# A change to a kernel

A Trainium2 kernel in raw Bass. Each change is traced through the code before it is run; then its result is given, and at the end why.

## The inputs

From the reference program:

~~~python
D_MODEL = 2048
BATCH = 1
SEQ = 256
DEPTH = 1
CHUNK = 64
Q_BLOCK = 128
MLA_HEADS = 8
MLA_Q_LORA = 512
MLA_KV_LORA = 256
MLA_NOPE = 128
MLA_ROPE = 64
MLA_V = 128
ROPE_THETA = 10000.0
FOX_HEADS = 8
FOX_HEAD_DIM = 128
D_FF = 4 * D_MODEL
EPS = 1e-6
OFF_CQ = 0
OFF_CKV = OFF_CQ + MLA_Q_LORA
OFF_KR = OFF_CKV + MLA_KV_LORA
OFF_FQ = OFF_KR + MLA_ROPE
OFF_FK = OFF_FQ + FOX_HEADS * FOX_HEAD_DIM
OFF_FV = OFF_FK + FOX_HEADS * FOX_HEAD_DIM
OFF_FF = OFF_FV + FOX_HEADS * FOX_HEAD_DIM
OFF_G = OFF_FF + FOX_HEADS
D_IN = OFF_G + 2 * D_MODEL
kernel_name = "hybrid_mla_fox_gated_block"
_drawn_inputs = setup_inputs
def setup_inputs(seed: int = 0) -> dict:
    key = jax.random.key(seed)
    ks = jax.random.split(key, 20)
    f32 = jnp.float32
    def w(k, shape, fan_in):
        return jax.random.normal(k, shape, f32) * (fan_in ** -0.5)
    def gain(k, shape):
        return 1.0 + 0.02 * jax.random.normal(k, shape, f32)
    return {
        "x": jax.random.normal(ks[0], (BATCH, SEQ, D_MODEL), f32),
        "attn_norm": gain(ks[1], (DEPTH, D_MODEL)),
        "w_in": w(ks[2], (DEPTH, D_MODEL, D_IN), D_MODEL),
        "fox_f_bias": jax.random.uniform(ks[3], (DEPTH, FOX_HEADS), f32, 1.0, 6.0),
        "q_norm": gain(ks[4], (DEPTH, MLA_Q_LORA)),
        "w_uq": w(ks[5], (DEPTH, MLA_Q_LORA, MLA_HEADS * (MLA_NOPE + MLA_ROPE)), MLA_Q_LORA),
        "kv_norm": gain(ks[6], (DEPTH, MLA_KV_LORA)),
        "w_ukv": w(ks[7], (DEPTH, MLA_KV_LORA, MLA_HEADS * (MLA_NOPE + MLA_V)), MLA_KV_LORA),
        "w_mla_branch": w(ks[8], (DEPTH, MLA_HEADS * MLA_V, D_MODEL), MLA_HEADS * MLA_V),
        "w_fox_branch": w(ks[9], (DEPTH, FOX_HEADS * FOX_HEAD_DIM, D_MODEL), FOX_HEADS * FOX_HEAD_DIM),
        "w_out": w(ks[10], (DEPTH, D_MODEL, D_MODEL), D_MODEL),
        "mlp_norm": gain(ks[11], (DEPTH, D_MODEL)),
        "w_up": w(ks[12], (DEPTH, D_MODEL, D_FF), D_MODEL),
        "w_down": w(ks[13], (DEPTH, D_FF, D_MODEL), D_FF),
        "final_norm": gain(ks[14], (D_MODEL,)),
    }
def setup_inputs(seed=0):
    import zlib
    import numpy as np
    out = dict(_drawn_inputs(seed))
    spreads = {}
    factors = {'attn_norm': 8.0, 'q_norm': 8.0, 'kv_norm': 8.0, 'mlp_norm': 9.471, 'final_norm': 7.739}
    for name, (base, spread) in spreads.items():
        noise = np.random.default_rng([zlib.crc32(name.encode()), seed]).standard_normal(out[name].shape)
        drawn = base * np.exp(spread * noise) if base else spread * noise
        out[name] = __import__('jax').numpy.asarray(drawn.astype(out[name].dtype))
    for name, factor in factors.items():
        out[name] = (out[name] * factor).astype(out[name].dtype)
    return out
~~~

## The kernel

This version passes the check below. Parts that the changes do not touch are left out, as marked.

~~~python
import math
from contextlib import ExitStack
import numpy as np
import concourse.bass as bass
from concourse import mybir
F32 = mybir.dt.float32
F32R = mybir.dt.float32r
ALU = mybir.AluOpType
ACT = mybir.ActivationFunctionType
AX = mybir.AxisListType
P = 128
D = 2048
T = 256
TB = T // P
CHUNK = 64
HEADS = 8
DH = 128
ROPE = 64
# ... lines 19 to 22 left out
KT = D // P
# ... lines 24 to 31 left out
SLABS, COLS = 4, 256
# ... lines 33 to 36 left out
FOX_SCALE = 1.0 / math.sqrt(DH)
MLA_SCALE = 1.0 / math.sqrt(DH + ROPE)
MASKED = -3.0e38
FF = ROPE
class Stage:
    def __init__(self, name, groups, units):
        self.name, self.groups, self.units = name, groups, units
        self.g0 = self.u0 = 0
# ... lines 45 to 61 left out
    for part in range(MLP_PARTS):
# ... lines 63 to 66 left out
        s.g0, s.u0 = g, u
# ... lines 68 to 70 left out
STAGES, N_GROUPS, N_UNITS = make_stages()
S = {s.name: s for s in STAGES}
assert N_UNITS % RING == 0
def make_due():
    due = [[] for _ in range(N_UNITS)]
    for s in STAGES:
        lead = RING if s.units > 1 else RING - 1
        for g in range(s.groups):
            last = s.u0 + (g // 2 if s.units == 0.5 else (g + 1) * s.units - 1)
            due[min(last + lead, N_UNITS - 1)].append((s, g))
    return due
DUE = make_due()
C_IDENT = 0
C_MASK_FOX = C_IDENT + P
# ... lines 85 to 92 stand in the diff
C_EPS = C_RIGHT_N + HEADS
C_COUNT = C_EPS + 1
G_ATTN = 0
G_Q = G_ATTN + KT
# ... lines 97 to 100 left out
G_COUNT = G_FBIAS + 1
def constants():
# ... lines 103 to 110 left out
    half = ROPE // 2
    inv = np.float32(1.0) / np.power(np.float32(ROPE_THETA),
                                     np.arange(0, ROPE, 2, dtype=np.float32) / np.float32(ROPE))
# ... lines 114 to 120 stand in the diff
        c[copy(n), C_LEFT + (0 if n >= 2 else 1)] = 1.0
        if n < 2:
            c[copy(n), C_RIGHT_M:C_RIGHT_M + HEADS] = -np.eye(HEADS)
# ... lines 124 to 127 left out
def program(nc, stream, x_t, consts, gains, out_t):
    sbuf0 = (nc.sbuf_base + 511) // 512 * 512
    kib = 1024
    def at(name, offset, *shape, dt=F32):
        return nc.alloc_sbuf_tensor_at(name, [P, *shape], dt, offset=sbuf0 + offset)
    raw = at("raw", 0, RING, SLABS, COLS)
    hl = at("hl", 16 * kib, RING, SLABS, 2, COLS, dt=F32R)
    H = 48 * kib
    o_fox = at("o_fox", H, HEADS, 2, T, dt=F32R)
    resid = at("resid", H, KT, T)
    o = H + 16 * kib
    cst = at("cst", o, C_COUNT)
    gain = at("gain", o + 8 * kib, G_COUNT)
# ... lines 141 to 150 stand in the diff
    x_hl = at("x_hl", A, KT, 2, T, dt=F32R)
    qn = at("qn", A, HEADS, T)
    kn = at("kn", A + 8 * kib, HEADS, T)
    v_mla = at("v_mla", A + 16 * kib, TB, HEADS * DH)
    qr = at("qr", A + 24 * kib, HEADS // 2, T)
    m_hl = at("m_hl", A, KT, 2, T, dt=F32R)
    B = A + 32 * kib
    fq = at("fq", B, HEADS, T)
    fk = at("fk", B + 8 * kib, HEADS, T)
    v_fox = at("v_fox", B + 16 * kib, TB, HEADS * DH)
    cq_hl = at("cq_hl", B + 24 * kib, KQ, 2, T, dt=F32R)
    o_mla = at("o_mla", B, HEADS, 2, T, dt=F32R)
# ... lines 163 to 169 stand in the diff
    gate = at("gate", C, 2 * KT, T)
    cq_z = at("cq_z", C, KQ, T)
# ... lines 172 to 178 left out
    ff_a = at("ff_a", C + 20 * kib, T)
    ff_b = at("ff_b", C + 21 * kib, T)
    ff_c = at("ff_c", C + 22 * kib, T)
    ff_hi = at("ff_hi", C + 23 * kib, T, dt=F32R)
    final_gain = at("final_gain", C, KT, T)
    final = at("final", C + 16 * kib, KT, T)
    hn_hl = at("hn_hl", C, KT, 2, T, dt=F32R)
    E = C + 32 * kib
    ckv_hl = at("ckv_hl", E, KKV, 2, T, dt=F32R)
    k_rope = at("k_rope", E + 4 * kib, 2, T)
# ... lines 189 to 195 stand in the diff
    ctx = ExitStack()
    with ctx:
        sem = lambda name: ctx.enter_context(nc.semaphore(name))
        bank = ctx.enter_context(nc.psum_tensor("bank", [P, 8, 512], F32))
# ... lines 200 to 202 left out
        halves_used = sem("halves_used")
        group_low = sem("group_low")
        group_out = sem("group_out")
        consts_in = sem("consts_in")
        gains_in = sem("gains_in")
# ... lines 208 to 214 stand in the diff
        tree = sem("tree")
# ... lines 216 to 229 stand in the diff
        bias_ready = sem("bias_ready")
        scored = sem("scored")
# ... lines 232 to 238 left out
        o_split = sem("o_split")
        gate_done = sem("gate_done")
        full_ready = sem("full_ready")
        full_hi = sem("full_hi")
        full_split = sem("full_split")
        relu_ready = sem("relu_ready")
        resid_done = sem("resid_done")
        resid_squared = sem("resid_squared")
        resid_summed = sem("resid_summed")
# ... lines 248 to 252 left out
        vec_step = sem("vec_step")
# ... lines 254 to 256 left out
        FULL0 = {"y_mla": 0}
        for i in range(MLP_PARTS):
            FULL0[f"up{i}"] = S["y_mla"].groups + i * FF_GROUPS
        X_NORM, Q_NORM, KV_NORM, MLP_NORM, LAST_NORM = range(5)
        NORMED0 = {Q_NORM: 0, KV_NORM: KQ // 2}
# ... lines 262 to 267 stand in the diff
                    body(g, g)
                return
            if (last - first) % 2:
                body(first, first)
                first += 1
# ... lines 273 to 275 left out
            elif last > first:
                with eng.Fori(0, (last - first) // 2) as i:
                    body(i * 2 + first, first)
                    body(i * 2 + (first + 1), first + 1)
        def slots_of(stage, g, j):
            if stage.units == 0.5:
                return [(stage.u0 + g // 2, (stage.u0 + j // 2) % RING)]
            n = stage.units
# ... lines 284 to 290 stand in the diff
                    if stage.units == 0.5 and j % 2:
                        return
# ... lines 293 to 296 left out
                first = LOOP_FROM.get(stage.name, 0)
# ... lines 298 to 301 left out
                if stage.name in ("cq", "fq", "y_fox"):
                    first = stage.groups
                last = stage.groups - (2 if stage is STAGES[-1] else 0)
                for g in range(min(first, stage.groups)):
                    turn(g, g)
                if first < last:
                    run(eng, stage, first, last, turn)
                    first = last
# ... lines 310 to 316 stand in the diff
        @block.sync
        def _(sp):
            for n in range(RING):
                sp.dma_start(x_in[:, 4 * n:4 * n + 4], x_t[:, 4 * n:4 * n + 4]).then_inc(x_loaded[n], 16)
                sp.dma_start(raw[:, n], stream[n]).then_inc(unit_loaded[n], 16)
            with sp.Fori(1, N_UNITS // RING) as turn:
                for k in range(RING):
                    sp.wait_ge(unit_split, turn * RING + (k + 1 - RING))
                    sp.dma_start(raw[:, k], stream[bass.ds(turn * RING + k, 1)].rearrange("a p s c -> p (a s) c"))\
                      .then_inc(unit_loaded[k], 16)
            for i in range(KT // 2):
                sp.wait_ge(final_done, i + 1)
                sp.dma_start(out_t[:, 2 * i:2 * i + 2], final[:, 2 * i:2 * i + 2]).then_inc(stored, 16)
# ... lines 330 to 342 stand in the diff
            nc.gpsimd.memset(right[:].bitcast(F32), 0.0).then_inc(zeroed, 1)
            for g in range(2):
                pool.wait_ge(qr_swapped, g + 1)
                table = lambda c: cst[:, c:c + T].unsqueeze(1).broadcast_to([P, 2, T])
                nc.gpsimd.tensor_tensor(qr_swap[:, g], qr_swap[:, g], table(C_SIN), ALU.mult).then_inc(pool_step, 1)
                nc.gpsimd.tensor_tensor(qr_z[:, g], qr_z[:, g], table(C_COS), ALU.mult).then_inc(pool_step, 1)
# ... lines 349 to 371 stand in the diff
                    pe.wait_ge(unit_split, n + 1)
                    slabs = range(SLABS)
                    if stage.units == 0.5:
                        slabs = range(2 * (j % 2), 2 * (j % 2) + 2)
                    if ready is not None:
                        ready(ui)
                    for s in slabs:
                        for sub in range(2 if narrow else 1):
                            x = moving(k)
                            first, end = k == 0, k == k_tiles - 1
                            for b in range(1 if narrow else 2):
                                ps = bank[:, b0 + b]
                                at_ = P * (sub if narrow else b)
                                if values:
# ... lines 386 to 388 left out
                                    last = nc.tensor.matmul(ps[:, T:], x[:, 1, tok], hl[:, slot, s, 0],
                                                            start=False, stop=end)
                                else:
                                    nc.tensor.matmul(ps, hl[:, slot, s, 0, at_:at_ + P],
                                                     x.rearrange("p h t -> p (h t)"), start=first, stop=False)
                                    last = nc.tensor.matmul(ps[:, T:], hl[:, slot, s, 1, at_:at_ + P], x[:, 0],
                                                            start=False, stop=end)
                            k += 1
                        if s % 2:
                            last.then_inc(halves_used, 1)
                assert k == k_tiles
            def x_ready(ui):
                pe.wait_ge(x_split, ui + 1)
            def x_ready_then_sum(ui):
# ... lines 403 to 412 stand in the diff
                    group(stage, g, j, lambda k: tile[:, k], k_tiles, **kw)
                run(pe, stage, first, last, body)
            def scores(i, branch):
                done = i + 4 * (branch == "mla")
                if done:
                    pe.wait_ge(max_ready, done)
# ... lines 419 to 422 left out
                for hh in range(2):
                    h = 2 * i + hh
                    for qs, ks, c0 in ((slice(0, P), slice(0, P), 0), (slice(P, T), slice(0, T), P)):
                        dst = bank[:, 4 + hh, c0:c0 + ks.stop]
# ... lines 427 to 467 left out
            plain(S["cq"], x_hl, KT, last=1, ready=x_ready)
            plain(S["cq"], x_hl, KT, first=1, ready=x_ready_then_sum)
            plain(S["ckv"], x_hl, KT)
# ... lines 471 to 483 stand in the diff
            attend(S["gates"], x_hl, KT, "fox")
            plain(S["gates"], x_hl, KT, first=8)
            pe.wait_ge(norm_split, KQ + KKV)
            plain(S["uq_nope"], cq_hl, KQ)
# ... lines 488 to 494 stand in the diff
                pe.wait_ge(o_split, HEADS // 2 + 2 * (ui + 1))
            plain(S["y_mla"], o_mla, HEADS, ready=mla_ready)
            def merged_ready(ui):
                pe.wait_ge(full_split, 2 * (ui + 1))
            plain(S["w_out"], m_hl, KT, ready=merged_ready)
            for i in range(MLP_PARTS):
# ... lines 501 to 513 stand in the diff
                act.wait_ge(unit_loaded[slot], (n - slot) * (16 // RING) + 16)
                if not isinstance(n, int) or n >= RING:
                    units_free(n)
                nc.scalar.activation(hl[:, slot, :, 0], raw[:, slot], ACT.Copy).then_inc(unit_hi, 1)
            def units_free(n):
                act.wait_ge(halves_used, n * 2 - 2 * (RING - 1))
            def low_half(stage, g, j):
                b0 = pair_of(stage, j)
                act.wait_ge(halves_used, halves_until(stage, g))
                if stage.g0 + j >= 2:
                    act.wait_ge(group_out, g + (stage.g0 - 1))
                scale = {"fq": FOX_SCALE, "uq_nope": MLA_SCALE, "uq_rope": MLA_SCALE}.get(stage.name, 1.0)
                n = 1 if stage.name == "krff" else 2
                nc.scalar.activation(part[:, (stage.g0 + j) % 2, 0:n], bank[:, b0:b0 + n, T:], ACT.Copy,
# ... lines 528 to 534 stand in the diff
                nc.scalar.activation(sq[:], resid[:, bass.ds(2 * g, 2)], ACT.Square).then_inc(resid_squared, 1)
            def resid_gain(g, dst, gcol, done):
                for b in range(2):
                    nc.scalar.activation(dst(bass.ds(2 * g + b, 1)), resid[:, bass.ds(2 * g + b, 1)], ACT.Copy,
                                         scale=gain[:, bass.ds(2 * g + (gcol + b), 1)]).then_inc(done, 1)
            def norm_his(norm, kt, src, dst, gcol):
                for k in range(kt):
                    if k % 2 == 0:
                        act.wait_ge(normed, NORMED0[norm] + k // 2 + 1)
                    nc.scalar.activation(dst[:, k, 0], src[:, k], ACT.Copy,
                                         scale=gain[:, gcol + k:gcol + k + 1]).then_inc(norm_hi, 1)
# ... lines 546 to 560 left out
            def out_hi(i):
                dst = o_fox if i < 4 else o_mla
                act.wait_ge(mixed, i + 1)
                h = 2 * (i % 4)
                nc.scalar.activation(dst[:, h:h + 2, 0], bank[:, 6].rearrange("p (h t) -> p h t", h=2),
                                     ACT.Copy).then_inc(o_hi, 1)
            def attention_step(step, pair0):
                if step == -1:
                    exps(pair0)
                elif step % 2 == 0:
                    prob_t_copy(pair0 + step // 2)
                    if step < 6:
# ... lines 573 to 593 stand in the diff
                if name == "cq" and g == 0:
                    act.wait_ge(consts_in, 16)
                    root(X_NORM, 4, D)
                low_half(stage, g, j)
                if name == "ckv":
                    act.wait_ge(scaled, S["krff"].g0)
                    nc.scalar.activation(cq_sq[:], cq_z[:], ACT.Square).then_inc(squares_ready, 1)
                    nc.scalar.activation(ckv_sq[:], ckv_z[:], ACT.Square).then_inc(squares_ready, 1)
                elif name == "fq" and g == 0:
                    root(Q_NORM, 4, Q_LORA)
# ... lines 604 to 616 stand in the diff
                    attention_step(g, 0)
                elif name == "gates":
                    act.wait_ge(scaled, g + stage.g0)
# ... lines 620 to 622 left out
                elif name == "uq_nope" and g == 0:
                    act.wait_ge(scaled, S["gates"].g0 + S["gates"].groups)
                    sigmoids(S["gates"].groups - 1)
                elif name == "ukv_v" and g == stage.groups - 1:
                    attention_step(-1, 4)
# ... lines 628 to 643 stand in the diff
        @block.vector
        def _(dve):
            steps = [0]
            def then_wait(ins):
                steps[0] += 1
                ins.then_inc(vec_step, 1)
                dve.wait_ge(vec_step, steps[0])
            def unit_to_lo(n, slot):
                dve.wait_ge(unit_hi, n + 1)
                nc.vector.tensor_tensor(hl[:, slot, :, 1], raw[:, slot], hl[:, slot, :, 0].bitcast(F32),
                                        ALU.subtract).then_inc(unit_split, 1)
            def high_half(stage, g, j):
# ... lines 656 to 668 stand in the diff
                final_dst = dst
                if name in FROM_X:
                    dst = total
                if name in ("fq", "uq_nope", "uq_rope"):
                    scale = FOX_SCALE if name == "fq" else MLA_SCALE
                    ins = nc.vector.scalar_tensor_tensor(dst, high, scale, low, ALU.mult, ALU.add)
                else:
                    ins = nc.vector.tensor_tensor(dst, high, low, ALU.add)
                ins.then_inc(group_out, 1)
                if name not in FROM_X:
                    return
                summed(stage, g)
# ... lines 681 to 687 stand in the diff
                    ins = nc.vector.tensor_tensor(final_dst, total, rstd_both(X_NORM), ALU.mult)
                ins.then_inc(scaled, 1)
                dve.wait_ge(scaled, g + (stage.g0 + 1))
            def rstd_both(norm):
# ... lines 692 to 703 stand in the diff
                dve.wait_ge(normed, NORMED0[norm] + kt // 2)
                for k in range(kt):
                    dve.wait_ge(norm_hi, SPLIT0[norm] + k + 1)
                    nc.vector.scalar_tensor_tensor(dst[:, k, 1], tmp[:, k], gain[:, gcol + k:gcol + k + 1],
                                                   dst[:, k, 0].bitcast(F32), ALU.mult,
                                                   ALU.subtract).then_inc(norm_split, 1)
            def sum_resid_squares(stage, g, i):
                n = g + (RESID0[stage.name] - (i * S["down0"].groups) + 1)
                dve.wait_ge(resid_squared, n)
                nc.vector.tensor_tensor(sq_sum[:, i], sq_sum[:, i], sq[:], ALU.add).then_inc(resid_summed, 1)
                dve.wait_ge(resid_summed, n)
            def swap_halves(dst, z, rows):
                for q in range(0, rows, 32):
                    ins = nc.vector.tensor_copy(dst[q:q + 32], z[q ^ 32:(q ^ 32) + 32])
                return ins
            def rotate_keys():
                r = slice(0, ROPE)
                then_wait(swap_halves(kr_swap, kr_z, ROPE))
                then_wait(nc.vector.tensor_tensor(kr_swap[r], kr_swap[r], cst[r, C_SIN:C_SIN + T], ALU.mult))
                then_wait(nc.vector.tensor_tensor(kr_z[r], kr_z[r], cst[r, C_COS:C_COS + T], ALU.mult))
                then_wait(nc.vector.tensor_tensor(k_rope[r, 0], kr_z[r], kr_swap[r], ALU.add))
                nc.vector.tensor_copy(k_rope[ROPE:, 1], k_rope[r, 0]).then_inc(rope_ready, 1)
            def forget_logits():
                f = slice(FF, P)
                then_wait(nc.vector.tensor_scalar(ff_a[f], kr_z[f], gain[f, G_FBIAS:G_FBIAS + 1], None, ALU.add))
                then_wait(nc.vector.scalar_tensor_tensor(ff_b[f], ff_a[f], -1.0, ff_a[f], ALU.mult, ALU.max))
                nc.vector.tensor_scalar(ff_a[f], ff_a[f], 0.0, None, ALU.min).then_inc(ff_abs, 1)
                dve.wait_ge(ff_abs, 1)
            def forget_sums():
# ... lines 733 to 739 stand in the diff
                nc.vector.tensor_tensor(ff_b[f], ff_c[f], hi, ALU.subtract)
                then_wait(nc.vector.tensor_scalar(ff_a[f], hi, cst[f, C_PART:C_PART + 1], None, ALU.mult))
                then_wait(nc.vector.scalar_tensor_tensor(ff_c[f], ff_b[f], cst[f, C_PART + 1:C_PART + 2], ff_a[f],
                                                         ALU.mult, ALU.add))
                then_wait(nc.vector.tensor_scalar(left[f], ff_c[f], cst[f, C_LEFT:C_LEFT + 1],
                                                  cst[f, C_LEFT + 1:C_LEFT + 2], ALU.mult, ALU.add))
            def bias_factor(i):
# ... lines 747 to 749 left out
                for hh in range(2):
                    h = 2 * i + hh
                    ins = nc.vector.tensor_scalar(right[f, hh], ff_c[f], cst[f, C_RIGHT_M + h:C_RIGHT_M + h + 1],
# ... lines 753 to 775 left out
            def out_lo(i):
                dst = o_fox if i < 4 else o_mla
                dve.wait_ge(o_hi, i + 1)
                h = 2 * (i % 4)
                nc.vector.tensor_tensor(dst[:, h:h + 2, 1], bank[:, 6].rearrange("p (h t) -> p h t", h=2),
                                        dst[:, h:h + 2, 0].bitcast(F32), ALU.subtract).then_inc(o_split, 1)
            def attention_step(step, pair0):
# ... lines 783 to 785 left out
                elif step % 2 == 0:
                    if step < 6:
                        maxima(pair0 + step // 2 + 1)
# ... lines 789 to 815 stand in the diff
                nc.vector.tensor_tensor(resid[:, two], resid[:, two], zsum[:], ALU.add).then_inc(resid_done, 1)
                dve.wait_ge(resid_done, g + (RESID0[stage.name] + 1))
                if stage.name == "w_out":
                    for b in range(2):
                        one = bass.ds(2 * g + b, 1)
                        dve.wait_ge(resid_hi, g * 2 + (b + 1))
                        ins = nc.vector.scalar_tensor_tensor(
                            hn_hl[:, one, 1], resid[:, one], gain[:, bass.ds(2 * g + (G_MLP + b), 1)],
                            hn_hl[:, one, 0].bitcast(F32), ALU.mult, ALU.subtract)
                    ins.then_inc(resid_split, 1)
# ... lines 826 to 844 stand in the diff
                    nc.vector.tensor_tensor(x_sq[:, k - 1], x_sq[:, k - 1], x_sq[:, k], ALU.add).then_inc(tree, 1)
                    if k == 3:
                        dve.wait_ge(tree, 2)
                        nc.vector.tensor_tensor(x_sq[:, 0], x_sq[:, 0], x_sq[:, 2],
                                                ALU.add).then_inc(squares_ready, 1)
            def take(stage, g, j):
# ... lines 851 to 873 stand in the diff
                    attention_step(-1, 0)
                elif name == "gates" and j < 8:
                    attention_step(g, 0)
                elif name == "uq_rope":
                    swap_queries(g)
# ... lines 879 to 899 stand in the diff
    at = [0]
    def columns(w, k_first=0, k_count=None):
        k_count = w.shape[0] // P if k_count is None else k_count
        w = w[k_first * P:(k_first + k_count) * P]
        groups = w.shape[1] // COLS
# ... lines 905 to 919 left out
    for first in (OFF_FQ, OFF_FK, OFF_FV):
# ... lines 921 to 959 left out
~~~

## The check

Each version is built for the chip and then run in the instruction-level simulator with its race detector on. The run must end, and the outputs must be finite and agree with the reference within bounds. A version can fail by a data race, a semaphore race, a deadlock, NaN or inf, wrong values, a read of memory that it has not written, or a refusal by the build. The simulator fills memory that was never written with NaN and refuses most reads of bytes that still belong to an earlier tile.

## Change 1, to the kernel above

~~~diff
--- before.py
+++ after.py
@@ -85,8 +85,8 @@
 C_MASK_MLA = C_MASK_FOX + 3 * P
 C_COS = C_MASK_MLA + 3 * P
 C_SIN = C_COS + T
-C_ONES = C_SIN + T
-C_PART = C_ONES + T
+C_ONE = C_SIN + T
+C_PART = C_ONE + 1
 C_LEFT = C_PART + 2
 C_RIGHT_M = C_LEFT + 2
 C_RIGHT_N = C_RIGHT_M + HEADS
@@ -114,7 +114,7 @@
     angle = (inv[p % half][:, None] * np.arange(T, dtype=np.float32)[None, :]).astype(np.float32)
     c[:, C_COS:C_COS + T] = np.cos(angle)
     c[:, C_SIN:C_SIN + T] = np.where(p % ROPE < half, -1.0, 1.0)[:, None] * np.sin(angle)
-    c[:, C_ONES:C_ONES + T] = 1.0
+    c[:, C_ONE] = 1.0
     copy = lambda n: slice(FF + n * HEADS, FF + (n + 1) * HEADS)
     for n in range(4):
         c[copy(n), C_PART + n % 2] = 1.0
@@ -141,10 +141,10 @@
     cols = at("cols", o + 8 * kib + 512, 4, 4)
     part = at("part", o + 9 * kib, 2, 2, T)
     zsum = at("zsum", o + 13 * kib, 2, T)
-    std = at("std", o + 15 * kib, 2, T)
+    pair_sum = at("pair_sum", o + 13 * kib, 2, 2, T)
     prob = at("prob", o + 19 * kib, 2, 3, P)
     prob_t = at("prob_t", o + 22 * kib, 2, 3, P)
-    full = at("full", o + 19 * kib, 2, T)
+    full = at("full", o + 19 * kib, 2, 2, T)
     relu = at("relu", o + 17 * kib, 2, T)
     assert C_COUNT * 4 <= 8 * kib and G_COUNT * 4 <= 512
     A = o + 25 * kib
@@ -163,7 +163,6 @@
     qr_z = at("qr_z", B + 16 * kib, 2, 2, T)
     qr_swap = at("qr_swap", B + 20 * kib, 2, 2, T)
     x_sq = at("x_sq", B, 4, 4, T)
-    x_gain = at("x_gain", B + 16 * kib, KT, T)
     u_hl = at("u_hl", A, D_FF // P // MLP_PARTS, 2, T, dt=F32R)
     C = B + 32 * kib
     x_in = at("x_in", C, KT, T)
@@ -189,7 +188,8 @@
     left = at("left", E + 6 * kib, T, dt=F32R)
     right = at("right", E + 7 * kib, 2, T, dt=F32R)
     rstd = at("rstd", E + 9 * kib, 5, T)
-    rstd_col = at("rstd_col", E + 14 * kib, TB)
+    std_col = at("std_col", E + 14 * kib, 5, TB)
+    rstd_col = at("rstd_col", E + 14 * kib + 64, 5, TB)
     sq = at("sq", E + 15 * kib, 2, T)
     sq_sum = at("sq_sum", E + 17 * kib, 2, 2, T)
     assert sbuf0 + E + 21 * kib <= nc.sbuf_usable_end, (sbuf0 + E + 21 * kib, nc.sbuf_usable_end)
@@ -208,7 +208,6 @@
         x_loaded = [sem(f"x_loaded{i}") for i in range(4)]
         resid_in = sem("resid_in")
         zeroed = sem("zeroed")
-        x_gained = sem("x_gained")
         x_hi = sem("x_hi")
         x_split = sem("x_split")
         x_squared = sem("x_squared")
@@ -216,14 +215,15 @@
         squares_ready = sem("squares_ready")
         squares_summed = sem("squares_summed")
         std_done = sem("std_done")
+        rstd_col_done = sem("rstd_col_done")
+        rstd_spread = sem("rstd_spread")
         rstd_ready = sem("rstd_ready")
-        rstd_turned = sem("rstd_turned")
         scaled = sem("scaled")
         normed = sem("normed")
         norm_hi = sem("norm_hi")
         norm_split = sem("norm_split")
         rope_ready = sem("rope_ready")
-        weighted = sem("weighted")
+        pair_used = sem("pair_used")
         ff_exp = sem("ff_exp")
         ff_ln = sem("ff_ln")
         ff_abs = sem("ff_abs")
@@ -262,6 +262,7 @@
         SPLIT0 = {Q_NORM: 0, KV_NORM: KQ}
         RESID0 = {"w_out": 0, "down0": S["w_out"].groups, "down1": 2 * S["w_out"].groups}
         FROM_X = ("cq", "ckv", "krff", "fq", "fk", "fv", "gates")
+        SHORT0, SHORT_GROUPS = S["uq_nope"].g0, S["y_fox"].g0 - S["uq_nope"].g0
         def run(eng, stage, first, last, body):
             if 2 * stage.units % RING:
                 for g in range(first, last):
@@ -284,7 +285,7 @@
             return [(g * n + (stage.u0 + k), (stage.u0 + j * n + k) % RING) for k in range(n)]
         def unit_index(stage, g, k):
             return stage.u0 + g // 2 if stage.units == 0.5 else stage.u0 + g * stage.units + k
-        LOOP_FROM = {"fk": 2, "gates": 10, "up0": 2}
+        LOOP_FROM = {"fk": 2, "gates": 10, "y_mla": 3, "up0": 2}
         def walk(eng, split, take):
             for stage in STAGES:
                 def turn(g, j, stage=stage):
@@ -310,7 +311,19 @@
                 for g in range(first, stage.groups):
                     turn(g, g)
         def pair_of(stage, j):
+            n = stage.g0 + j - SHORT0
+            if 0 <= n < SHORT_GROUPS:
+                return 2 * (n % 4)
             return 2 * ((stage.g0 + j) % 2)
+        assert pair_of(S['ukv_v'], 0) == 4
+        def wait_for_banks(pe, stage, g, j):
+            n = stage.g0 + j - SHORT0
+            if 2 <= n < 4:
+                pe.wait_ge(o_split, HEADS // 2)
+            elif 4 <= n < SHORT_GROUPS:
+                pe.wait_ge(group_out, g + (stage.g0 - 3))
+            elif stage.g0 + j >= 2:
+                pe.wait_ge(group_out, g + (stage.g0 - 1))
         def halves_until(stage, g):
             halves = int(2 * stage.units)
             return g * halves + (int(2 * stage.u0) + halves)
@@ -330,13 +343,8 @@
             sp.wait_ge(stored, 16 * (KT // 2))
         @block.gpsimd
         def _(pool):
+            pool.wait_ge(x_loaded[2], 16)
             pool.dma_start(cst[:], consts).then_inc(consts_in, 16)
-            pool.wait_ge(gains_in, 16)
-            for i in range(4):
-                q = slice(4 * i, 4 * i + 4)
-                pool.wait_ge(x_loaded[i], 16)
-                g4 = gain[:, G_ATTN + 4 * i:G_ATTN + 4 * i + 4].unsqueeze(2).broadcast_to([P, 4, T])
-                nc.gpsimd.tensor_tensor(x_gain[:, q], x_in[:, q], g4, ALU.mult).then_inc(x_gained, 1)
             nc.gpsimd.memset(sq_sum[:], 0.0).then_inc(zeroed, 1)
             nc.gpsimd.memset(k_rope[:], 0.0).then_inc(zeroed, 1)
             nc.gpsimd.memset(left[:].bitcast(F32), 0.0).then_inc(zeroed, 1)
@@ -349,23 +357,48 @@
                 pool.wait_ge(pool_step, 2 * (g + 1))
                 nc.gpsimd.tensor_tensor(qr[:, 2 * g:2 * g + 2], qr_z[:, g], qr_swap[:, g],
                                         ALU.add).then_inc(rope_ready, 1)
+            pool.wait_ge(gate_done, S["gates"].groups)
+            for g in range(S["y_fox"].groups):
+                gs = slice(KT + 2 * g, KT + 2 * g + 2)
+                pool.wait_ge(group_out, S["y_fox"].g0 + g + 1)
+                nc.gpsimd.tensor_tensor(gate[:, gs], gate[:, gs], pair_sum[:, g % 2], ALU.mult).then_inc(pair_used, 1)
             pool.wait_ge(halves_used, halves_until(S["y_fox"], S["y_fox"].groups - 1))
             pool.dma_start(resid[:], x_t).then_inc(resid_in, 16)
+            done = S["y_fox"].groups
+            pool.wait_ge(pair_used, done)
+            for g in range(S["y_mla"].groups):
+                pool.wait_ge(group_out, S["y_mla"].g0 + g + 1)
+                gs = slice(2 * g, 2 * g + 2)
+                nc.gpsimd.tensor_tensor(gate[:, gs], gate[:, gs], pair_sum[:, g % 2], ALU.mult).then_inc(pair_used, 1)
+                pool.wait_ge(pair_used, done + g + 1)
+                if g >= 2:
+                    pool.wait_ge(full_split, g - 1)
+                nc.gpsimd.tensor_tensor(full[:, g % 2], gate[:, gs], gate[:, KT + 2 * g:KT + 2 * g + 2],
+                                        ALU.add).then_inc(full_ready, 1)
         @block.tensor
         def _(pe):
             def norm_sum(norm, b, tiles):
-                if norm in (MLP_NORM, LAST_NORM):
-                    pe.wait_ge(resid_summed, (norm - MLP_NORM + 1) * S["w_out"].groups)
-                else:
+                if norm == MLP_NORM:
+                    pe.wait_ge(resid_summed, S["w_out"].groups)
+                elif norm != LAST_NORM:
                     pe.wait_ge(squares_ready, norm + 1)
-                for i, tile in enumerate(tiles):
-                    last = nc.tensor.matmul(bank[:, b, 0:T], cst[:, C_ONES:C_ONES + P], tile,
-                                            start=i == 0, stop=i == len(tiles) - 1)
+                for tb in range(TB):
+                    for i, tile in enumerate(tiles):
+                        if norm == LAST_NORM and tb == 0 and i in (0, 2):
+                            pe.wait_ge(resid_summed, 2 * S["w_out"].groups - 1 + i // 2)
+                        last = nc.tensor.matmul(bank[:, b, T + tb:T + tb + 1], tile[:, tb * P:tb * P + P],
+                                                cst[:, C_ONE:C_ONE + 1], start=i == 0, stop=i == len(tiles) - 1)
                 last.then_inc(squares_summed, 1)
+            def spread(norm, b):
+                pe.wait_ge(rstd_col_done, norm + 1)
+                for tb in range(TB):
+                    last = nc.tensor.matmul(bank[:, b, tb * P:tb * P + P],
+                                            rstd_col[:, norm, tb:tb + 1].broadcast_to([P, P]),
+                                            cst[:, C_IDENT:C_IDENT + P], start=True, stop=True)
+                last.then_inc(rstd_spread, 1)
             def group(stage, g, j, moving, k_tiles, values=False, narrow=False, ready=None):
                 b0 = pair_of(stage, j)
-                if stage.g0 + j >= 2:
-                    pe.wait_ge(group_out, g + (stage.g0 - 1))
+                wait_for_banks(pe, stage, g, j)
                 k = 0
                 units = slots_of(stage, g, j)
                 for ui, (n, slot) in enumerate(units):
@@ -403,10 +436,19 @@
                 if ui == 2:
                     pe.wait_ge(consts_in, 16)
                     norm_sum(X_NORM, 4, [x_sq[:, 0, k] for k in range(4)])
+                elif ui == 3:
+                    spread(X_NORM, 4)
+            def spread_q_kv(ui):
+                if ui == 3:
+                    spread(Q_NORM, 4)
+                    spread(KV_NORM, 5)
             def resid_ready(ui):
                 pe.wait_ge(resid_split, 2 * (ui + 1))
                 if ui == 3:
                     norm_sum(MLP_NORM, 4, [sq_sum[:, 0, k] for k in range(2)])
+            def spread_mlp(ui):
+                if ui == 3:
+                    spread(MLP_NORM, 4)
             def plain(stage, tile, k_tiles, first=0, last=None, **kw):
                 last = stage.groups if last is None else last
                 def body(g, j):
@@ -471,13 +513,10 @@
             plain(S["krff"], x_hl, KT, narrow=True)
             plain(S["fq"], x_hl, KT, last=1)
             pe.wait_ge(rstd_ready, X_NORM + 1)
-            for tb in range(TB):
-                last = nc.tensor.transpose(bank[:, 7, tb * P:tb * P + P], rstd[:, X_NORM, tb * P:tb * P + P],
-                                           cst[:, C_IDENT:C_IDENT + P])
-            last.then_inc(rstd_turned, 1)
             norm_sum(Q_NORM, 4, [cq_sq[:, k] for k in range(KQ)])
             norm_sum(KV_NORM, 5, [ckv_sq[:, k] for k in range(KKV)])
-            plain(S["fq"], x_hl, KT, first=1)
+            plain(S["fq"], x_hl, KT, first=1, last=2, ready=spread_q_kv)
+            plain(S["fq"], x_hl, KT, first=2)
             plain(S["fk"], x_hl, KT)
             plain(S["fv"], x_hl, KT, values=True)
             pe.wait_ge(scaled, S["fk"].g0 + S["fk"].groups)
@@ -488,7 +527,7 @@
             plain(S["uq_rope"], cq_hl, KQ)
             plain(S["ukv_k"], ckv_hl, KKV)
             plain(S["ukv_v"], ckv_hl, KKV, values=True)
-            pe.wait_ge(group_out, S["ukv_k"].g0 + S["ukv_k"].groups)
+            pe.wait_ge(group_out, S["ukv_v"].g0 + 1)
             pe.wait_ge(o_split, HEADS // 2)
             attend(S["y_fox"], o_fox, HEADS, "mla")
             def mla_ready(ui):
@@ -501,13 +540,15 @@
                 up = S[f"up{i}"]
                 if i == 0:
                     plain(up, hn_hl, KT, last=1, ready=resid_ready)
-                    plain(up, hn_hl, KT, first=1)
+                    plain(up, hn_hl, KT, first=1, last=2, ready=spread_mlp)
+                    plain(up, hn_hl, KT, first=2)
                 else:
                     plain(up, hn_hl, KT)
                 def hidden_ready(ui, base=FULL0[f"up{i}"]):
                     pe.wait_ge(full_split, base + 2 * (ui + 1))
                 plain(S[f"down{i}"], u_hl, D_FF // P // MLP_PARTS, ready=hidden_ready)
-            norm_sum(LAST_NORM, 4, [sq_sum[:, 1, k] for k in range(2)])
+            norm_sum(LAST_NORM, 4, [sq_sum[:, 1, k] for k in range(2)] + [sq[:, k] for k in range(2)])
+            spread(LAST_NORM, 5)
         @block.scalar
         def _(act):
             def unit_to_hi(n, slot):
@@ -528,7 +569,7 @@
                                      scale=scale).then_inc(group_low, 1)
             def root(norm, b, d):
                 act.wait_ge(squares_summed, norm + 1)
-                nc.scalar.activation(std[:, norm % 2], bank[:, b, 0:T], ACT.Sqrt, scale=1.0 / d,
+                nc.scalar.activation(std_col[:, norm], bank[:, b, T:T + TB], ACT.Sqrt, scale=1.0 / d,
                                      bias=cst[:, C_EPS:C_EPS + 1]).then_inc(std_done, 1)
             def square_resid(stage, g):
                 act.wait_ge(resid_done, g + (RESID0[stage.name] + 1))
@@ -573,21 +614,25 @@
                         exps(pair0 + step // 2 + 1)
                 else:
                     out_hi(pair0 + step // 2)
-            def value_hi(stage, g, dst):
+            def value_hi(stage, g, j, dst):
                 f = g + FULL0[stage.name]
                 if stage.name != "y_mla":
                     act.wait_ge(relu_ready, f + (1 - FULL0["up0"]))
-                    nc.scalar.activation(full[:], relu[:], ACT.Square).then_inc(full_ready, 1)
+                    nc.scalar.activation(full[:, j % 2], relu[:], ACT.Square).then_inc(full_ready, 1)
                 act.wait_ge(full_ready, f + 1)
-                nc.scalar.activation(dst[:, bass.ds(2 * g, 2), 0], full[:], ACT.Copy).then_inc(full_hi, 1)
+                nc.scalar.activation(dst[:, bass.ds(2 * g, 2), 0], full[:, j % 2], ACT.Copy).then_inc(full_hi, 1)
             act.dma_start(gain[:], gains).then_inc(gains_in, 16)
+            act.wait_ge(gains_in, 16)
             def split(stage, g, j, k):
                 if stage.name == "cq" and g == 0:
-                    act.wait_ge(x_gained, k + 1)
-                    nc.scalar.activation(x_hl[:, 4 * k:4 * k + 4, 0], x_gain[:, 4 * k:4 * k + 4],
-                                         ACT.Copy).then_inc(x_hi, 1)
+                    act.wait_ge(x_loaded[k], 16)
+                    for i in range(4 * k, 4 * k + 4):
+                        nc.scalar.activation(x_hl[:, i, 0], x_in[:, i], ACT.Copy,
+                                             scale=gain[:, G_ATTN + i:G_ATTN + i + 1]).then_inc(x_hi, 1)
                 elif stage.name == "cq":
                     nc.scalar.activation(x_sq[:, k], x_in[:, 4 * k:4 * k + 4], ACT.Square).then_inc(x_squared, 1)
+                elif stage.name == "up0" and j == 1 and k == 2:
+                    root(MLP_NORM, 4, D)
                 unit_to_hi(*slots_of(stage, g, j)[k])
             def take(stage, g, j):
                 name = stage.name
@@ -604,13 +649,14 @@
                     root(KV_NORM, 5, KV_LORA)
                 elif name == "fq" and g == 1:
                     norm_his(Q_NORM, KQ, cq_n, cq_hl, G_Q)
+                elif name == "fq" and g == 2:
                     norm_his(KV_NORM, KKV, ckv_n, ckv_hl, G_KV)
-                elif name == "fq" and g == 3:
+                elif name == "fk" and g == 0:
                     act.wait_ge(ff_abs, 1)
                     nc.scalar.activation(ff_c[FF:], ff_b[FF:], ACT.Exp, scale=-1.0).then_inc(ff_exp, 1)
                     act.wait_ge(ff_exp, 1)
                     nc.scalar.activation(ff_b[FF:], ff_c[FF:], ACT.Ln,
-                                         bias=cst[FF:, C_ONES:C_ONES + 1]).then_inc(ff_ln, 1)
+                                         bias=cst[FF:, C_ONE:C_ONE + 1]).then_inc(ff_ln, 1)
                 elif name == "fv" and j == stage.groups - 1:
                     attention_step(-1, 0)
                 elif name == "gates" and j < 8:
@@ -628,16 +674,20 @@
                 elif name == "y_fox":
                     attention_step(g, 4)
                 elif name == "y_mla":
-                    value_hi(stage, g, m_hl)
+                    if j:
+                        value_hi(stage, g - 1, j - 1, m_hl)
+                    if j == stage.groups - 1:
+                        value_hi(stage, g, j, m_hl)
                 elif name == "w_out":
                     square_resid(stage, g)
                     resid_gain(g, lambda k: hn_hl[:, k, 0], G_MLP, resid_hi)
                 elif name.startswith("up"):
-                    if name == "up0" and j == 0:
-                        root(MLP_NORM, 4, D)
-                    value_hi(stage, g, u_hl)
+                    value_hi(stage, g, j, u_hl)
                 elif name == "down1":
-                    square_resid(stage, g)
+                    if j < stage.groups - 1:
+                        square_resid(stage, g)
+                    else:
+                        act.wait_ge(resid_done, RESID0[name] + g + 1)
                     resid_gain(g, lambda k: final_gain[:, k], G_FINAL, gain_done)
             walk(act, split, take)
             root(LAST_NORM, 4, D)
@@ -656,13 +706,16 @@
                 b0 = pair_of(stage, j)
                 dve.wait_ge(group_low, g + (stage.g0 + 1))
                 low, name = part[:, (stage.g0 + j) % 2], stage.name
+                merging = {"y_fox": 0, "y_mla": S["y_fox"].groups}.get(name)
+                if merging is not None and merging + j >= 2:
+                    dve.wait_ge(pair_used, g + (merging - 1))
                 two = bass.ds(2 * g, 2)
                 dst = {"cq": lambda: cq_z[:, two], "ckv": lambda: ckv_z[:, two],
                        "krff": lambda: kr_z[:], "fq": lambda: fq[:, two], "fk": lambda: fk[:, two],
                        "fv": lambda: v_fox[:, :, bass.ds(COLS * g, COLS)], "gates": lambda: gate[:, two],
                        "uq_nope": lambda: qn[:, two], "uq_rope": lambda: qr_z[:, g],
                        "ukv_k": lambda: kn[:, two],
-                       "ukv_v": lambda: v_mla[:, :, bass.ds(COLS * g, COLS)]}.get(name, lambda: zsum[:])()
+                       "ukv_v": lambda: v_mla[:, :, bass.ds(COLS * g, COLS)]}.get(name, lambda: zsum[:] if merging is None else pair_sum[:, j % 2])()
                 high, total = bank[:, b0:b0 + 2, 0:T], zsum[:]
                 if name == "krff":
                     high, low, total = bank[:, b0, 0:T], low[:, 0], zsum[:, 0]
@@ -681,7 +734,7 @@
                 if name == "fv":
                     for tb in range(TB):
                         ins = nc.vector.tensor_scalar(v_fox[:, tb, bass.ds(COLS * g, COLS)], zsum[:, tb],
-                                                      rstd_col[:, tb:tb + 1], None, ALU.mult)
+                                                      rstd_col[:, X_NORM, tb:tb + 1], None, ALU.mult)
                 elif name == "krff":
                     ins = nc.vector.tensor_tensor(final_dst, total, rstd[:, X_NORM], ALU.mult)
                 else:
@@ -692,12 +745,16 @@
                 return rstd[:, norm].unsqueeze(1).broadcast_to([P, 2, T])
             def reciprocal_rms(norm):
                 dve.wait_ge(std_done, norm + 1)
-                nc.vector.reciprocal(rstd[:, norm], std[:, norm % 2]).then_inc(rstd_ready, 1)
+                nc.vector.reciprocal(rstd_col[:, norm], std_col[:, norm]).then_inc(rstd_col_done, 1)
+            def take_rstd(norm):
+                dve.wait_ge(rstd_spread, norm + 1)
+                nc.vector.tensor_copy(rstd[:, norm], bank[:, 5 if norm == KV_NORM else 4, 0:T])\
+                  .then_inc(rstd_ready, 1)
                 dve.wait_ge(rstd_ready, norm + 1)
             def summed(stage, g):
                 dve.wait_ge(group_out, g + (stage.g0 + 1))
             def norm(norm, kt, src, tmp, dst, gcol):
-                reciprocal_rms(norm)
+                take_rstd(norm)
                 for j in range(kt // 2):
                     nc.vector.tensor_tensor(tmp[:, 2 * j:2 * j + 2], src[:, 2 * j:2 * j + 2], rstd_both(norm),
                                             ALU.mult).then_inc(normed, 1)
@@ -733,7 +790,7 @@
                 f = slice(FF, P)
                 dve.wait_ge(ff_ln, 1)
                 then_wait(nc.vector.tensor_tensor(ff_a[f], ff_a[f], ff_b[f], ALU.subtract))
-                then_wait(nc.vector.tensor_tensor_scan(ff_c[f], cst[f, C_ONES:C_ONES + T], ff_a[f], 0.0,
+                then_wait(nc.vector.tensor_tensor_scan(ff_c[f], cst[f, C_ONE:C_ONE + 1].broadcast_to([P - FF, T]), ff_a[f], 0.0,
                                                        ALU.mult, ALU.add))
                 then_wait(nc.vector.tensor_copy(ff_hi[f], ff_c[f]))
                 hi = ff_hi[f].bitcast(F32)
@@ -789,27 +846,15 @@
                         normalize(pair0 + step // 2 + 1)
                 else:
                     out_lo(pair0 + step // 2)
-            def value_lo(stage, g, dst):
+            def value_lo(stage, g, j, dst):
                 f = g + FULL0[stage.name]
                 dve.wait_ge(full_hi, f + 1)
-                nc.vector.tensor_tensor(dst[:, bass.ds(2 * g, 2), 1], full[:],
+                nc.vector.tensor_tensor(dst[:, bass.ds(2 * g, 2), 1], full[:, j % 2],
                                         dst[:, bass.ds(2 * g, 2), 0].bitcast(F32),
                                         ALU.subtract).then_inc(full_split, 1)
             def swap_queries(g):
                 summed(S["uq_rope"], g)
                 swap_halves(qr_swap[:, g], qr_z[:, g], P).then_inc(qr_swapped, 1)
-            def fox_gated(g):
-                summed(S["y_fox"], g)
-                gs = slice(KT + 2 * g, KT + 2 * g + 2)
-                then_wait(nc.vector.tensor_tensor(gate[:, gs], gate[:, gs], zsum[:], ALU.mult))
-            def merge(g):
-                summed(S["y_mla"], g)
-                nc.vector.tensor_tensor(zsum[:], zsum[:], gate[:, bass.ds(2 * g, 2)], ALU.mult).then_inc(weighted, 1)
-                dve.wait_ge(weighted, g + 1)
-                nc.vector.tensor_tensor(full[:], zsum[:], gate[:, bass.ds(2 * g + KT, 2)],
-                                        ALU.add).then_inc(full_ready, 1)
-                dve.wait_ge(full_ready, g + 1)
-                value_lo(S["y_mla"], g, m_hl)
             def add_resid(stage, g):
                 summed(stage, g)
                 two = bass.ds(2 * g, 2)
@@ -826,19 +871,33 @@
                     sum_resid_squares(stage, g, 0)
                 elif stage.name == "down1":
                     sum_resid_squares(stage, g, 1)
-            def hidden(stage, g):
+            def last_resid(stage, g):
+                b0 = pair_of(stage, g)
+                two = slice(2 * g, 2 * g + 2)
+                dve.wait_ge(halves_used, halves_until(stage, g))
+                then_wait(nc.vector.tensor_tensor(zsum[:], bank[:, b0:b0 + 2, 0:T], resid[:, two], ALU.add))
+                dve.wait_ge(group_low, stage.g0 + g + 1)
+                nc.vector.tensor_tensor(resid[:, two], zsum[:], part[:, (stage.g0 + g) % 2],
+                                        ALU.add).then_inc(resid_done, 1)
+                dve.wait_ge(resid_done, RESID0[stage.name] + g + 1)
+                nc.vector.tensor_tensor(sq[:], resid[:, two], resid[:, two], ALU.mult).then_inc(resid_summed, 1)
+            def hidden(stage, g, j):
                 summed(stage, g)
                 f = g + FULL0[stage.name]
                 nc.vector.scalar_tensor_tensor(relu[:], zsum[:], 0.0, rstd_both(MLP_NORM), ALU.max,
                                                ALU.mult).then_inc(relu_ready, 1)
                 dve.wait_ge(relu_ready, f + (1 - FULL0["up0"]))
-                value_lo(stage, g, u_hl)
+                value_lo(stage, g, j, u_hl)
             def split(stage, g, j, k):
                 if stage.name == "cq" and g == 0:
-                    q = slice(4 * k, 4 * k + 4)
-                    dve.wait_ge(x_hi, k + 1)
-                    nc.vector.tensor_tensor(x_hl[:, q, 1], x_gain[:, q], x_hl[:, q, 0].bitcast(F32),
-                                            ALU.subtract).then_inc(x_split, 1)
+                    for i in range(4 * k, 4 * k + 4):
+                        dve.wait_ge(x_hi, i + 1)
+                        ins = nc.vector.scalar_tensor_tensor(
+                            x_hl[:, i, 1], x_in[:, i], gain[:, G_ATTN + i:G_ATTN + i + 1],
+                            x_hl[:, i, 0].bitcast(F32), ALU.mult, ALU.subtract)
+                    ins.then_inc(x_split, 1)
+                elif stage.name == "up0" and j == 1 and k == 2:
+                    reciprocal_rms(MLP_NORM)
                 unit_to_lo(*slots_of(stage, g, j)[k])
                 if stage.name == "cq" and g == 1 and k in (1, 3):
                     dve.wait_ge(x_squared, k + 1)
@@ -851,23 +910,27 @@
                 name = stage.name
                 if name == "cq" and g == 0:
                     reciprocal_rms(X_NORM)
-                elif name == "y_fox" and g == 0:
-                    dve.wait_ge(gate_done, S["gates"].groups)
+                    take_rstd(X_NORM)
                 elif name == "w_out" and j == 0:
                     dve.wait_ge(resid_in, 16)
+                if stage is STAGES[-1] and j == stage.groups - 1:
+                    last_resid(stage, g)
+                    return
                 high_half(stage, g, j)
                 if name == "krff":
                     dve.wait_ge(consts_in, 16)
                     dve.wait_ge(zeroed, 4)
                     rotate_keys()
+                elif name == "fq" and g == 0:
+                    reciprocal_rms(Q_NORM)
+                    reciprocal_rms(KV_NORM)
                 elif name == "fq" and g == 1:
                     norm(Q_NORM, KQ, cq_z, cq_n, cq_hl, G_Q)
+                elif name == "fq" and g == 2:
                     norm(KV_NORM, KKV, ckv_z, ckv_n, ckv_hl, G_KV)
-                elif name == "fq" and g == 2:
+                elif name == "fq" and g == 3:
                     forget_logits()
-                elif name == "fk" and j == 0:
-                    dve.wait_ge(rstd_turned, 1)
-                    then_wait(nc.vector.tensor_copy(rstd_col[:], bank[:, 7, 0:T:P]))
+                elif name == "fk" and g == 1:
                     forget_sums()
                     bias_factor(0)
                 elif name == "fv" and j == stage.groups - 1:
@@ -879,21 +942,25 @@
                 elif name == "ukv_v" and g == stage.groups - 1:
                     attention_step(-1, 4)
                 elif name == "y_fox":
-                    fox_gated(g)
                     attention_step(g, 4)
                 elif name == "y_mla":
-                    merge(g)
+                    if j:
+                        value_lo(stage, g - 1, j - 1, m_hl)
+                    if j == stage.groups - 1:
+                        value_lo(stage, g, j, m_hl)
                 elif name in RESID0:
                     add_resid(stage, g)
                 elif name.startswith("up"):
                     if name == "up0" and j == 0:
-                        reciprocal_rms(MLP_NORM)
-                    hidden(stage, g)
+                        take_rstd(MLP_NORM)
+                    hidden(stage, g, j)
             walk(dve, split, take)
             reciprocal_rms(LAST_NORM)
+            dve.wait_ge(rstd_spread, LAST_NORM + 1)
             for k in range(0, KT, 2):
                 dve.wait_ge(gain_done, k + 2)
-                nc.vector.tensor_tensor(final[:, k:k + 2], final_gain[:, k:k + 2], rstd_both(LAST_NORM),
+                nc.vector.tensor_tensor(final[:, k:k + 2], final_gain[:, k:k + 2],
+                                        bank[:, 5, 0:T].unsqueeze(1).broadcast_to([P, 2, T]),
                                         ALU.mult).then_inc(final_done, 1)
 def pack_stream(w_in, w_uq, w_ukv, w_mla_branch, w_fox_branch, w_out, w_up, w_down):
     stream = np.empty((N_UNITS, P, SLABS, COLS), w_in.dtype)
~~~

### Trace

1. Hunks in order.
- Constants: `C_ONES` (256 columns) becomes the one-column `C_ONE`.
- SBUF: `pair_sum` at o+13k, `full` doubled, `std` and `x_gain` dropped, `std_col` and 5-row `rstd_col` added.
- Semaphores: `rstd_col_done`, `rstd_spread`, `pair_used` added; `x_gained`, `rstd_turned`, `weighted` dropped.
- `LOOP_FROM["y_mla"]=3`; `pair_of` rotates four bank pairs in the short stages; `wait_for_banks` added.
- Pool: x gain work removed; the y_fox and y_mla gating added.
- PE: `norm_sum` gives columns, `spread` gives rows; call points move; the pre-MLA wait changes.
- ACT: `root` to `std_col`, x scaled directly, `value_hi` delayed one group for y_mla, last square dropped.
- DVE: `pair_sum` destinations, `take_rstd`, `last_resid`, moved forget and norm calls, final product from PSUM.

2. SBUF overlaps. `pair_sum` is 4096 bytes, 13k to 17k, over `zsum` and the old `std`; `relu` starts at 17k. `full` is 19k to 23k, over `prob` and the first KiB of `prob_t`. Could MLA attention still be reading `prob_t`? Pool's first `full` write waits for `group_out` of y_mla group 0, whose matmuls waited `o_split` up to 4+2·2=8, so all attention is out. `std_col` takes 40 bytes and `rstd_col` starts 64 bytes on, below `sq` at E+15k. These are disjoint.

3. x path. ACT waits `gains_in` and `x_loaded[k]`, writes `x_hl[:, i, 0]` with `gain` as scale; DVE waits `x_hi` ≥ i+1 and subtracts. The gain and x bytes reach DVE through ACT's waits. Is `x_in` overwritten early by `cq_z`? DVE waits `x_squared` 4 in the cq g=1 split, before the cq group 0 take. Ordered.

4. Norm algebra. `tile[:, tb*P..]` stationary times the `[P,1]` ones gives [128 tokens,1] at column T+tb. The tb=1 start clears bits, not data, by the Trainium skill's PSUM page, and tb=0 is already complete. `spread`: lhsT[k,m]=r[k], identity moving, so out[m,n]=r[n]. Both are sound.

5. Can `spread(X_NORM)` at cq g=1, ui=3 block DVE for ever? PE needs `unit_split` 8 and `rstd_col_done` 1. `make_due` puts cq group 0 at unit 3+4=7. The walk's middle is left out, but the final group is due at N_UNITS-1, the unit it consumes itself, so a due take must follow that unit's split. DVE then does the reciprocal, PE spreads, `take_rstd` passes. Q and KV follow at fq g=1, ui=3, with the fq group 0 take doing both reciprocals. MLP: sum at up0 g0 ui3, root and reciprocal at unit 6, spread at unit 7, `take_rstd` in the up0 group 0 take. Counts go 1,2,3,4,5. No cycle.

6. Bank 4 reuse: `norm_sum(Q_NORM)` follows `rstd_ready` ≥ 1; the fox scores come after the `scaled` wait for fk, past DVE's KV copy. Closed.

7. Short stages: groups cq2, ckv1, krff1, fq4, fk4, fv4, gates16 put SHORT0 at 32. n=0: bank 0, `group_out` ≥31, group 30 out. n=2 and 3: banks 4 and 6, `o_split` 4, fox over. n=4: G=36, wait 33, group 32 out. n=13: bank 2, wait for group 41, bank 2. y_fox G=46 takes bank 0, wait 45, group 44 (n=12, bank 0). MLA scores need banks 4 and 5: `ukv_v.g0+1` is n=10, the last user of that pair. Banks 6 and 7 come from n=11; the attend body is left out, but its probabilities come from DVE steps issued after ukv_v's last take. All orders hold as far as printed.

8. Is `j == stage.groups - 1` ever met for y_mla inside a loop? Units are 2 and lead 4, so takes lag two groups: groups 6 and 7 are due at w_out units 1 and 3, outside y_mla's loop. The group 0 take falls at turn 2, so a loop from 3 keeps `if j` away from zero. The same lead of 4 makes `fk` g==1 fall at turn 2; with two turns left, the branch in lines 273 to 275 decides whether g is a plain integer. Those lines are left out; no fault can be drawn from them.

9. Pool handshake. y_fox g=2: DVE waits `pair_used` 1. y_mla g=0 waits 7 (slot 0 last used by y_fox g=6), g=1 waits 8, g=7 waits 14. Pool's add for g=2 waits `full_split` 1, given by DVE in take j=1; `full_ready` 1 needs no split. For g=7 it waits 6, from take j=6. w_out ui=3 waits `full_split` 8, from the group 7 take after w_out unit 3's split. `zsum` is next written in w_out, after `full_hi` 8. No deadlock, no stale slot. Pool operands are all SBUF.

10. Forget chain: `ff_abs` at fq g3, exp and ln in ACT's fk g0, sums in DVE's fk g1. The scan's ones operand is a step-0 view of one written column, starting on partition 64 like the others. Fine.

11. `last_resid`, group 7 of down1. DVE waits `halves_used`, then reads `bank[:, b0:b0+2, 0:T]`. ACT's `low_half` waits the same count and reads `bank[:, b0:b0+2, T:]`. Does anything order the two? DVE's `group_low` wait stands after its read, whereas `high_half` has it before. So ScalarE and VectorE read the same two banks and quadrants at about the same time. The Trainium skill's PSUM page says two engines' reads of one bank × quadrant collide on the chip, even at disjoint columns. The bytes are disjoint and neither access writes, so there is no data race in the byte sense; a detector that counts read against read in a bank would report it here.

12. Rest of the tail: `resid_summed` is 8+7=15 for `sq_sum` and 16 for `sq`, matching the two PE waits. DVE rewrites `sq` only after group 6's sum waited. ACT waits `resid_done` 24 before the gains. `rstd_spread` 5 precedes the read of bank 5. Values agree.

13. Weighing. Waits, counts, banks and algebra close. The riskiest new access is `last_resid`'s early bank read: its data is closed by `dve.wait_ge(halves_used, ...)`, while its overlap with ACT's read is not closed and could be called a bank conflict. As both sides only read and their columns differ, the forecast leans to a pass, with B as the main alternative.

Verdict before the run: it passes the check (chance of passing: 62 in 100).

### Result

The version failed with a data race.

~~~text
PsumBankConflict: PSUM bank conflict (core 0): Activation READ(bank) and the earlier DVE READ(bank) both use PSUM bank 2, partitions 0-31, and nothing orders them: the earlier instruction is DVE instruction #884 and engine Activation is only synchronized with DVE instructions through #883.
Prior Instruction I-8024 : DVE TensorTensor wait:S[halves_used]>=912 out=[dt.float32@zsum_57_set:[[512, 128], [1, 512]]] in=[dt.float32@bank_set+1024:[[4096, 128], [512, 2], [1, 256]], dt.float32@resid_52_set+3584:[[4096, 128], [1, 512]]] op=AluOpType.add  update:S[vec_step]++1
Current Instruction I-6249 : ACT Activation wait:S[group_out]>=116 out=[dt.float32@part_56_set+512:[[1024, 128], [1, 512]]] in=[dt.float32@bank_set+1280:[[4096, 128], [512, 2], [1, 256]], 0, 1, 0] func=ActivationFunctionType.Copy  update:S[group_low]++1
~~~

## Trying a fix

Step 11 found this: DVE #884 is the first add of `last_resid`, reading bank 2 after only `halves_used` 912, and I-6249 is `low_half` of the same group. The repair can order the two reads, as `high_half` does by waiting for `group_low` first.

~~~diff
--- before.py
+++ after.py
@@ -875,7 +875,6 @@
                 b0 = pair_of(stage, g)
                 two = slice(2 * g, 2 * g + 2)
-                dve.wait_ge(halves_used, halves_until(stage, g))
+                dve.wait_ge(group_low, stage.g0 + g + 1)
                 then_wait(nc.vector.tensor_tensor(zsum[:], bank[:, b0:b0 + 2, 0:T], resid[:, two], ALU.add))
-                dve.wait_ge(group_low, stage.g0 + g + 1)
                 nc.vector.tensor_tensor(resid[:, two], zsum[:], part[:, (stage.g0 + g) % 2],
                                         ALU.add).then_inc(resid_done, 1)
~~~

`group_low` 118 comes from ACT's read of the same banks, which itself waited `halves_used` 912, so the one wait orders both the matmuls and ACT's read before DVE's add. `low_half` needs `group_out` 116, already given by group 5, so no cycle arises. Counts and space stay. The tail after this point, `sq`, bank 4 and bank 5, had not necessarily been reached by the detector, and is the remaining risk. Chance of passing: 88 in 100.

The patched version passed the check.

The run confirms the diagnosis: with `group_low` waited for first, the conflict is gone and the rest of the tail passes too; the patched version was not run on a chip. The patch cures the fault. It gives up the overlap in which DVE's first add of the last group could start before ACT's `low_half` had finished. The dropped `halves_used` wait is still covered through ACT's own wait.

## Why change 1 failed

The rule that decides the case is that two engines may not use one PSUM bank and quadrant unordered, even for two reads; it comes from the message and from the Trainium skill's PSUM page. Before the change this group went through `high_half`, whose `group_low` wait precedes its bank read. By that page, overlapping reads raise `PSUM_COLLISION` and mostly return wrong data, so on a chip the run would end with an error, and mostly with wrong data read, whenever the two overlapped.

The trace in hindsight. Step 11 found the exact pair, pointed to the late `group_low` wait, stated the rule and said that a detector counting read against read in a bank would report it. Step 13 then set it aside: "As both sides only read and their columns differ". Bytes and columns were the wrong unit; bank by quadrant was the right one.

Step 13's "Waits, counts, banks and algebra close" is false for the banks, as a later sentence of the same step leaves the overlap with ACT's read "not closed". It then ranked that open fault below a pass, as only an alternative.

Step 12's "Values agree" holds for the values and semaphore counts of the tail, but says nothing of the bank's two readers.

To carry over. When a change removes or moves a wait that ordered two engines' PSUM accesses, check by bank and quadrant, not by bytes: two unordered accesses from different engines conflict, even when both are reads.
